# A change to a kernel

A Trainium2 kernel in raw Bass. Each change is traced through the code before it is run; then its result is given, and at the end why.

## The inputs

From the reference program:

~~~python
D_MODEL = 1024
BATCH = 1
SEQ = 256
DEPTH = 2
N_MIXERS = 2
N_POOL_LAYERS = (DEPTH + 1) // 2
N_MOBA_LAYERS = DEPTH // 2
POOL_WINDOWS = (2, 4, 8, 16)
N_POOL_GROUPS = len(POOL_WINDOWS)
POOL_GROUP = D_MODEL // N_POOL_GROUPS
HEAD_DIM = 64
N_HEADS = D_MODEL // HEAD_DIM
MOBA_BLOCK = 256
MOBA_TOPK = 3
Q_CHUNK = 128
NUM_BUCKETS = 32
MAX_DISTANCE = 1024
D_FF = 4 * D_MODEL
EPS = 1e-6
DEPTH_2 = 1
N_META = 16
GDN_HEADS = D_MODEL // 256
GDN_DK = 128
GDN_DV = 128
FOX_HEADS = D_MODEL // 128
FOX_DH = 64
D_MIX = GDN_HEADS * GDN_DV + FOX_HEADS * FOX_DH
CONV_K = 4
CHUNK = 64
BLOCK_Q = 128
D_FF_2 = -(-8 * D_MODEL // (3 * 256)) * 256
MASK_VALUE = -1e30
GDN_QKV = 2 * GDN_HEADS * GDN_DK + GDN_HEADS * GDN_DV
IN_SIZES = (GDN_HEADS * GDN_DK, GDN_HEADS * GDN_DK, GDN_HEADS * GDN_DV, GDN_HEADS * GDN_DV,
            GDN_HEADS, GDN_HEADS,
            FOX_HEADS * FOX_DH, FOX_HEADS * FOX_DH, FOX_HEADS * FOX_DH, FOX_HEADS)
D_IN = sum(IN_SIZES)
def setup_inputs(seed=0):
    out = dict(first_inputs(seed))
    for name, value in second_inputs(seed + 1).items():
        if name != "x":
            out[name + "_2"] = value
    return out
def setup_inputs(seed=0):
    import zlib
    import numpy as np
    out = dict(_drawn_inputs(seed))
    spreads = {}
    factors = {'norm_mix': 6.763,
     'norm_mlp': 3.533,
     'pool_scale': 3.283,
     'attn_norm_w_2': 3.532,
     'gdn_norm_w_2': 22.208,
     'ffn_norm_w_2': 12.621,
     'final_norm_w_2': 23.117,
     'fgate_b_2': 2.99}
    for name, (base, spread) in spreads.items():
        noise = np.random.default_rng([zlib.crc32(name.encode()), seed]).standard_normal(out[name].shape)
        drawn = base * np.exp(spread * noise) if base else spread * noise
        out[name] = __import__('jax').numpy.asarray(drawn.astype(out[name].dtype))
    for name, factor in factors.items():
        out[name] = (out[name] * factor).astype(out[name].dtype)
    return out
~~~

## The kernel

This version passes the check below. Parts that the changes do not touch are left out, as marked.

~~~python
# ... lines 1 to 3 stand in the diff
import concourse.bass as bass
from concourse import mybir
F32 = mybir.dt.float32
F32R = mybir.dt.float32r
ALU = mybir.AluOpType
ACT = mybir.ActivationFunctionType
AX_X = mybir.AxisListType.X
P = 128
SEQ = 256
NM = SEQ // P
D = 1024
KD = D // P
META = 16
TT = META + SEQ
EPS = 1e-6
NEG = -1e30
R = 4
SLOT = 4096
HALF = SLOT // 2
# ... lines 23 to 25 left out
HEADS, DH = 16, 64
BUCKETS = 32
FH = 8
GH = 4
# ... lines 30 to 36 left out
N_WIN, T_WIN = 73, 41
N_WOUT, T_WOUT = 80, 48
N_FFN, T_FFN = 82, 50
PASSES = [(0, 0), (0, 1), (1, 0)]
def slot_of(n):
    return {40: 2, 42: 0, 44: 2}.get(n, n % R)
def landed(n):
    s = slot_of(n)
    return s, 16 * len([i for i in range(n + 1) if slot_of(i) == s])
def build(nc, a, out):
    ctx = ExitStack()
    with ctx:
# ... lines 49 to 52 left out
        raw = sb("raw", [P, R, SLOT])
        w_at = nc.sbuf_base
        wh = sb("wh", [P, 2, HALF], F32R)
        wl = sb("wl", [P, 2, HALF], F32R)
        x = sb("x", [P, NM, D])
        f_at = nc.sbuf_base
        hf = sb("hf", [P, KD, TT])
        H = sb("H", [P, KD, TT], F32R)
        L = sb("L", [P, KD, TT], F32R)
        gate = [sb(f"gate{i}", [P, D]) for i in range(2)]
        ident = sb("ident", [P, P])
# ... lines 64 to 86 left out
        stat = sb("stat", [P, 8, 4])
# ... lines 88 to 90 left out
        rsum = sb("rsum", [P, 32])
        rrec = sb("rrec", [P, 32])
# ... lines 93 to 95 left out
        def at(name, off_k, shape, dt=F32):
            n = int(np.prod(shape[1:]))
            w0 = int(off_k * 256)
            v = arena[0:shape[0], w0:w0 + n]
            if dt is not F32:
                v = v.bitcast(dt)
            if len(shape) == 3:
                v = v.rearrange("p (a b) -> p a b", a=shape[1])
            if len(shape) == 4:
                v = v.rearrange("p (a b c) -> p a b c", a=shape[1], b=shape[2])
            return v
        def fixed(base, name, off_k, shape):
            return nc.alloc_sbuf_tensor_at(name, shape, F32, offset=base + int(off_k * 1024))
        tok = at("tok", 0, [P, NM, D])
# ... lines 110 to 129 left out
        tokm = at("tokm", 32, [META, D])
        gT = at("gT", 8, [P, 12, TT + 3])
        yT = at("yT", 21.5, [P, 12, TT])
        fT = at("fT", 34.5, [P, 12, TT])
        zs = at("zs", 47.5, [P, NM, 512])
        masks = gate[0][:, :].rearrange("p (l c) -> p l c", l=8)
        ncT = at("ncT", 58, [FH, TT])
# ... lines 137 to 156 stand in the diff
        T_ = fixed(w_at, "T_", 12, [P, NM, GH, P])
        EGb = fixed(w_at, "EGb", 16, [P, NM, GH, P])
        R1m = fixed(w_at, "R1m", 24, [META, GH, P])
        Kdm = fixed(w_at, "Kdm", 26, [META, GH, P])
        qsq = fixed(w_at, "qsq", 28, [P, NM, GH, P])
        DL = at("DL", 0, [P, NM, GH, P])
        E_ = at("E_", 4, [P, NM, GH, P])
# ... lines 164 to 173 left out
        ps = ctx.enter_context(nc.psum_tensor("ps", [P, 8, 512], F32))
# ... lines 175 to 178 left out
        NAMES = """x_in c_in cc_set mod_accb mod_accu pg_set par_in rb_in oh_in f_out tb_in made ptr pcopied c_e c_s
            cpad_z cpad_set mod_rd mod_chain mod_acc mod_mm mod_col split_h split_l split_used
            gate_diag gate_mm gate_set gate_out gate_in mods_set f_mm f_sb
            sq_done rstd_done xn_done tr_done hf_done hs_h hs_l sc_chain
            pool_chain  res_mul res_add res_add1  y_done
            r_done a_done th_done tl_done
# ... lines 185 to 191 stand in the diff
        S = {n: sem(n) for n in NAMES.split()}
        wmod = [a["w_mod"][l].rearrange("(k p) n -> p k n", p=P) for l in range(2)]
        wup = [a["w_up"][l].rearrange("(k p) n -> p k n", p=P) for l in range(2)]
# ... lines 195 to 203 left out
        WIN_COLS = [0, 512, 1024, 1536, 2056, 2568, 3080]
# ... lines 205 to 212 left out
        def count(lv, g):
            return sum(len(groups(i)) for i in range(1, lv)) + g
        block = ctx.enter_context(nc.Block())
        @block.sync
        def _(e):
# ... lines 218 to 271 left out
            for i in range(2, 7):
                free_split(T_QKV + (3 if i == 5 else i - 4))
                src = wqkv[:, :, 512 * i:512 * i + 512] if i < 6 else wo[:, :, 0:512]
# ... lines 275 to 302 left out
            for i in range(9):
# ... lines 304 to 309 left out
                src = win_w[:, :, WIN_COLS[i]:WIN_COLS[i] + 512] if i < 7 else wout[:, :, 512 * (i - 7):512 * (i - 6)]
# ... lines 311 to 342 left out
        def _(e):
# ... lines 344 to 347 left out
            e.affine_select(out=ident[:, :], in_=ident[:, :], compare_op=ALU.not_equal, fill=1.0, base=0,
                            pattern=[[-1, P]], channel_multiplier=1).then_inc(S["made"], 1)
# ... lines 350 to 363 left out
            e.affine_select(out=wtri[:, :], in_=wtri[:, :], compare_op=ALU.is_ge, fill=0.0, base=-(META + P),
                            pattern=[[1, META + P + TT]], channel_multiplier=-1).then_inc(S["made2"], 1)
# ... lines 366 to 418 left out
            e.affine_select(out=masks[:, 7, :], in_=masks[:, 7, :], compare_op=ALU.is_gt, fill=0.0, base=0,
                            pattern=[[-1, P]], channel_multiplier=1).then_inc(S["made2"], 1)
            e.wait_ge(S["made2"], 9)
            def bc(col, n, w):
                return col.unsqueeze(2).broadcast_to([n, GH, w])
# ... lines 424 to 428 left out
            e.tensor_tensor(DLm[0:META], masks[0:META, 7, 0:META].unsqueeze(1).broadcast_to([META, GH, META]),
                            bc(gdec[0:META, 0, :], META, META), ALU.mult).then_inc(S["dl_p"], 1)
            e.wait_ge(S["nc_set"], 1)
            e.dma_start(forget_rows.rearrange("(h t) -> h t", h=FH), ncT).then_inc(S["nc_out"], 16)
# ... lines 433 to 436 left out
            for i in range(2):
                hs = slice(4 * i, 4 * i + 4)
                e.affine_select(out=cm0[:, hs, :], in_=cm1[:, hs, 0:META + P], compare_op=ALU.is_ge, fill=NEG, base=META,
                                pattern=[[0, 4], [-1, META + P]], channel_multiplier=1).then_inc(S["cm_set"], 1)
# ... lines 441 to 446 stand in the diff
            for m in range(NM):
                e.wait_ge(S["at_d"], 2 + m)
                e.tensor_tensor(Al[:, m], AT[:, m], ident[:, :].unsqueeze(1).broadcast_to([P, GH, P]),
# ... lines 450 to 452 left out
            for m in range(NM):
                e.tensor_tensor(AT[:, m], AT[:, m], bc(f[:, 1 + m, :], P, P), ALU.mult).then_inc(S["at_f"], 1)
            e.tensor_tensor(ATm[0:META], ATm[0:META], bc(f[0:META, 0, :], META, META), ALU.mult).then_inc(S["at_f"], 1)
            def level_mask(lv, g):
                if g < 2:
                    e.tensor_tensor(Al[:, g], AT[:, g], masks[:, lv, :].unsqueeze(1).broadcast_to([P, GH, P]),
                                    ALU.mult).then_inc(S["al_p"], 1)
                else:
                    e.tensor_tensor(Alm[0:META], ATm[0:META], masks[0:META, lv, 0:META].unsqueeze(1)
                                    .broadcast_to([META, GH, META]), ALU.mult).then_inc(S["al_p"], 1)
# ... lines 463 to 465 left out
                level_mask(0, g)
            e.wait_ge(S["silu_set"], 4)
# ... lines 468 to 479 stand in the diff
                    e.wait_ge(S["gt_d"], 2)
                    e.wait_ge(S["f_set"], 4)
                    e.wait_ge(S["rinv_set"], 1)
                    for m in range(NM):
                        e.tensor_tensor(R1[:, m], v_t[:, m], bc(nrm[:, 1, 1, 1 + m, :], P, P), ALU.mult).then_inc(S["sc_p"], 1)
                if lv == 2:
                    e.tensor_tensor(R1m[:, :, :], kv_m[:, 1], bc(nrm[0:META, 1, 1, 0, :], META, P), ALU.mult).then_inc(S["sc_p"], 1)
                    e.tensor_tensor(Kdm[:, :, :], kv_m[:, 0], bc(coef[0:META, 2, 0, :], META, P), ALU.mult).then_inc(S["sc_p"], 1)
                if lv in (3, 4):
                    m = lv - 3
                    e.tensor_tensor(R2[:, m], k_t[:, m], bc(EG[:, 1 + m, 0:4], P, P), ALU.mult).then_inc(S["sc_p"], 1)
                    e.tensor_tensor(Kd[:, m], k_t[:, m], bc(coef[:, 2, 1 + m, :], P, P), ALU.mult).then_inc(S["sc_p"], 1)
                if lv == 5:
                    for m in range(NM):
                        qT_m = yT[:, 0:GH, META + P * m:META + P * m + P]
                        e.tensor_tensor(qsq[:, m], qT_m, qT_m, ALU.mult).then_inc(S["qg_p"], 1)
                    e.wait_ge(S["eg_set"], 2)
                    for m in range(NM):
                        e.tensor_tensor(QgT[:, m], yT[:, 0:GH, META + P * m:META + P * m + P], EGb[:, m], ALU.mult
                                        ).then_inc(S["qg_p"], 1)
            for lv in range(1, 7):
                for g in groups(lv):
                    if lv > 1:
                        e.wait_ge(S["x_mm"], count(lv - 1, g) + 1)
# ... lines 504 to 509 stand in the diff
            e.wait_ge(S["cc_set"], 1)
# ... lines 511 to 523 stand in the diff
                        src = raw[:, slot, 0:words].rearrange("p (k n) -> p k n", n=512)[
                            :, 4 * (q % 2):4 * (q % 2) + 4, 256 * hb:256 * hb + 256]
# ... lines 526 to 532 stand in the diff
            nfm = [0]
            def stats(res, ready=None):
                for m in range(NM):
# ... lines 536 to 548 left out
            def to_hf(scale=None, shift=None):
                i = nfm[0]
                nfm[0] += 1
                for k in range(KD):
                    e.wait_ge(S["tr_done"], 4 * i + k // 2 + 1)
                    src = ps[:, 4 + k // 2, (k % 2) * SEQ:(k % 2 + 1) * SEQ]
                    if scale is None:
                        ins = e.activation(hf[:, k, META:TT], src, ACT.Copy)
                    elif shift is None:
                        ins = e.activation(hf[:, k, META:TT], src, ACT.Copy, scale=scale[:, k:k + 1])
                    else:
                        ins = e.activation(hf[:, k, META:TT], src, ACT.Identity,
                                           scale=scale[:, k:k + 1], bias=shift(k))
                    ins.then_inc(S["hf_done"], 1)
# ... lines 563 to 635 left out
            for h in range(HEADS):
                for m in range(NM):
                    c0, w = ((256, 128), (0, 256))[m]
# ... lines 639 to 641 left out
                    e.activation(P_sc[:, h % 2, c0:c0 + w], t_sc[:, h % 4, c0:c0 + w], ACT.Exp, scale=-1.0,
                                 bias=stat[:, 4 + m, h % 4:h % 4 + 1],
                                 accum_out=rsum[:, (h // 4) * 8 + m * 4 + h % 4:(h // 4) * 8 + m * 4 + h % 4 + 1]
# ... lines 645 to 667 left out
            e.activation(stat[0:META, 1, NM:NM + 1], stat[0:META, 0, NM:NM + 1], ACT.Sqrt, scale=1.0 / D,
                         bias=epsc[0:META, :]).then_inc(S["sqm_done"], 1)
# ... lines 670 to 733 left out
            for h in range(FH + 1):
                if h < FH:
                    for m in range(NM):
                        c0, w = ((TT, META + P), (0, TT))[m]
                        e.wait_ge(S["ft_set"], 2 * h + m + 1)
# ... lines 739 to 754 stand in the diff
            def hv(b, n=P, w=P):
                return ps[0:n, b, 0:GH * w].rearrange("p (h c) -> p h c", h=GH)
            for g in range(3):
                e.wait_ge(S["t0_mm"], g + 1)
                if g < 2:
                    e.activation(T_[:, g], hv(4 + g), ACT.Copy).then_inc(S["t0_ev"], 1)
                else:
                    e.activation(Tm[0:META], hv(6, META, META), ACT.Copy).then_inc(S["t0_ev"], 1)
            for i, (dst, src) in enumerate([(v_t[:, 0], hv(7)), (v_t[:, 1], hv(4)),
                                            (kv_m[:, 0], hv(5, META)), (kv_m[:, 1], hv(6, META))]):
                e.wait_ge(S["gt_mm"], 3 + i)
                e.activation(dst, src, ACT.Copy).then_inc(S["gt_a"], 1)
            for lv in range(1, 7):
                for g in groups(lv):
                    e.wait_ge(S["x_mm"], count(lv, g) + 1)
                    if g < 2:
# ... lines 771 to 779 stand in the diff
                    e.activation(junk_o[:, 4 * m + h, :], ps[:, m, P * h:P * h + P], ACT.Square,
                                 accum_out=onrm[:, 0, m, h:h + 1]).then_inc(S["on_sq"], 1)
                e.wait_ge(S["on_sq"], 5 * m + 4)
# ... lines 783 to 792 stand in the diff
            split(T_FFN, N_FFN % R, before(N_FFN) + 32, cols=True, qs=(2, 3))
            def g_silu(j, t):
                e.wait_ge(S["split_used"], 2 * t + 1)
# ... lines 796 to 798 left out
            def g_aTh(j, buf):
                e.wait_ge(S["ga_done"], j + 1)
                e.activation(aTh[buf][:, 0:2, :], act[:, 0:2, :], ACT.Copy).then_inc(S["gth_done"], 1)
# ... lines 802 to 827 left out
        def _(e):
# ... lines 829 to 862 left out
            def mod_halves(j, r, ks):
                base = nch[0] + 14 * (j - 2)
# ... lines 865 to 924 left out
            def rstd(m):
# ... lines 926 to 928 left out
                e.reciprocal(stat[:, 2, m:m + 1], stat[:, 1, m:m + 1]).then_inc(S["rstd_done"], 1)
                e.wait_ge(S["rstd_done"], i + 1)
            def normalise_tile(m):
                rstd(m)
                e.tensor_scalar(tok[:, m, :], x[:, m, :], stat[:, 2, m:m + 1], None, ALU.mult).then_inc(S["xn_done"], 1)
            def normalise():
# ... lines 935 to 954 stand in the diff
                            :, 4 * (q % 2):4 * (q % 2) + 4, 256 * hb:256 * hb + 256]
# ... lines 956 to 962 stand in the diff
            def residual(g, made, done, b=0, then=None):
                i = nr[0]
                nr[0] += 1
                e.wait_ge(*made)
                def gated(m, c):
                    e.wait_ge(*done[2 * m + c])
                    e.tensor_tensor(tok[:, m, 512 * c:512 * c + 512], ps[:, b + 2 * m + c, :],
                                    gate[g][:, 512 * c:512 * c + 512], ALU.mult).then_inc(S["res_mul"], 1)
                def add(c):
# ... lines 972 to 996 left out
            src = hf
            for lv in range(4):
# ... lines 999 to 1004 left out
                src = dst
# ... lines 1006 to 1028 left out
            used, y = S["split_used"], S["y_done"]
# ... lines 1030 to 1094 left out
            def scores(h):
                for m in range(NM):
                    c0, w = ((256, 128), (0, 256))[m]
# ... lines 1098 to 1100 left out
                    e.tensor_tensor_reduce(out=t_sc[:, h % 4, c0:c0 + w], in0=ps[:, 4 + h % 4, c0:c0 + w],
                                           in1=backwards(TB[:, h, 0:w]), scale=-float(DH) ** -0.5, scalar=3e38,
                                           op0=ALU.add, op1=ALU.min,
                                           accum_out=stat[:, 4 + m, h % 4:h % 4 + 1]).then_inc(S["t_set"], 1)
# ... lines 1105 to 1220 left out
            def bc(col, n, w):
                return col.unsqueeze(2).broadcast_to([n, GH, w])
# ... lines 1223 to 1230 left out
                    e.tensor_tensor(dst[:, m], hv(b + m), E_[:, m], ALU.mult).then_inc(S["at_d"], 1)
            def key_factors():
                for s in range(3):
                    n, src = (META, dgm[0:META]) if s == 0 else (P, Al[:, s - 1])
# ... lines 1235 to 1245 left out
            def first_inverse():
                for g in range(3):
                    e.wait_ge(S["al_p"], g + 1)
                    if g < 2:
                        e.tensor_tensor(TT_[:, g], ident[:, :].unsqueeze(1).broadcast_to([P, GH, P]), Al[:, g],
                                        ALU.subtract).then_inc(S["t0_set"], 1)
                    else:
# ... lines 1253 to 1265 stand in the diff
                    for m in range(NM):
                        c0, w = ((TT, META + P), (0, TT))[m]
                        if h >= 2:
                            e.wait_ge(S["fp_set"], 2 * (h - 2) + m + 1)
                        e.tensor_tensor_reduce(out=t_f[:, h % 2, c0:c0 + w], in0=ps[:, 4 + h % 2, c0:c0 + w],
                                               in1=(cm0, cm1)[m][:, h, :], scale=-float(DH) ** -0.5, scalar=3e38,
                                               op0=ALU.add, op1=ALU.min,
                                               accum_out=stat[:, 4 + m, h % 2:h % 2 + 1]).then_inc(S["ft_set"], 1)
                if h == 0:
# ... lines 1275 to 1298 stand in the diff
                        last = e.tensor_tensor(TT_[:, g], TT_[:, g], hv(6 + g), ALU.subtract)
                        if lv < 6:
                            last = e.tensor_tensor(T_[:, g], T_[:, g], hv(3 + g), ALU.subtract)
                    else:
                        e.tensor_tensor(TTm[0:META], TTm[0:META],
                                        ps[0:META, 5, 64:128].rearrange("p (h c) -> p h c", h=GH), ALU.subtract)
                        last = e.tensor_tensor(Tm[0:META], Tm[0:META], hv(5, META, META), ALU.subtract)
                    last.then_inc(S["t_up"], 1)
# ... lines 1307 to 1312 stand in the diff
            def out_bias(m):
                e.wait_ge(S["on_sq"], 5 * m + 4)
                e.scalar_tensor_tensor(out=onrm[:, 1, m, :], in0=onrm[:, 0, m, :], scalar=1.0 / P, in1=coef[:, 3, 1 + m, :],
                                       op0=ALU.mult, op1=ALU.add).then_inc(S["ob_set"], 1)
            e.wait_ge(S["q_set"], 1)
            e.wait_ge(S["s1_mm"], 1)
            e.tensor_copy(Sst, hv(5)).then_inc(S["s_set"], 1)
            for m in range(NM):
                e.wait_ge(S["ws_mm"], m + 1)
# ... lines 1322 to 1327 stand in the diff
                        e.scalar_tensor_tensor(out=Sst[:, h, :], in0=Sst[:, h, :], scalar=EG[:, 1, 8 + h:9 + h],
                                               in1=ps[:, 7, P * h:P * h + P], op0=ALU.mult, op1=ALU.add
                                               ).then_inc(S["s_set"], 1)
                    out_bias(0)
            e.wait_ge(S["oz_set"], 2)
            for m in range(NM):
# ... lines 1334 to 1336 left out
                e.reciprocal(onrm[:, 2, m, :], onrm[:, 0, m, :]).then_inc(S["on_set"], 1)
                e.wait_ge(S["on_set"], m + 1)
                v = tok[:, m, 0:512]
                e.tensor_tensor(v.rearrange("p (h d) -> p h d", h=GH), hv(m), bc(onrm[:, 2, m, :], P, P), ALU.mult
                                ).then_inc(S["og_set"], 1)
# ... lines 1342 to 1358 stand in the diff
            def g_mul(j, t):
                e.wait_ge(S["gr_done"], j + 1)
                e.wait_ge(S["split_used"], 2 * t + 2)
# ... lines 1362 to 1395 left out
        def _(e):
# ... lines 1397 to 1430 left out
            def feature_major(ready, free=()):
                for s, v in free:
                    e.wait_ge(s, v)
                for m in range(NM):
                    e.wait_ge(*ready[m])
                    for k in range(KD):
                        ins = e.transpose(ps[:, 4 + k // 2, (k % 2) * SEQ + P * m:(k % 2) * SEQ + P * m + P],
                                          tok[:, m, P * k:P * k + P], ident[:, :])
                        if m == 1 and k % 2:
                            ins.then_inc(S["tr_done"], 1)
            def xn_ready():
                i = nx[0]
                nx[0] += 1
                return [(S["xn_done"], 2 * i + 1), (S["xn_done"], 2 * i + 2)]
            ng = [0]
            fresh = [None]
# ... lines 1447 to 1451 left out
            def rows_half(hb, b, name, src=(H, L)):
                w = [q[:, hb, :].rearrange("p (k n) -> p k n", k=4) for q in (wh, wl)]
                for m in range(NM):
                    bank = b(m) if callable(b) else b + m
# ... lines 1456 to 1464 left out
            def wo_out(t):
                for hb in range(2):
                    half(t, hb)
                    rows_half(hb, lambda m: 2 * m, "y_done").then_inc(S["split_used"], 1)
                for m in range(NM):
                    for hb in range(2):
                        w = [q[:, hb, :].rearrange("p (k n) -> p k n", k=4) for q in (wh, wl)]
                        if m == 0:
                            half(t + 1, hb)
                        for k in range(4):
                            for n, (xa, wb) in enumerate(PASSES):
                                ins = e.matmul(ps[:, 2 * m + 1, :], (H, L)[xa][:, 4 * hb + k, META + P * m:META + P * m + P],
                                               w[wb][:, k, :], start=(hb == 0 and k == 0 and n == 0),
                                               stop=(hb == 1 and k == 3 and n == 2))
                        if m == 1:
                            ins.then_inc(S["split_used"], 1)
                        elif hb == 1:
                            ins.then_inc(S["y_done"], 1)
# ... lines 1483 to 1491 left out
            def half(t, hb):
                e.wait_ge(S["split_l"], 4 * t + 2 * hb + 2)
# ... lines 1494 to 1542 left out
            def open_y(*ready):
                e.wait_ge(*ready)
                for b in range(4):
                    e.matmul(ps[:, b, :], zrow[:, :], zrow[:, 0:1].broadcast_to([1, 512]), start=True, stop=False)
# ... lines 1547 to 1790 left out
            def fox_scores(h):
# ... lines 1792 to 1801 left out
                ins.then_inc(S["fs_mm"], 2)
            e.wait_ge(S["pj_ev"], 26)
            fox_scores(0)
            for m in range(NM):
                for h in range(GH):
                    ins = e.matmul(ps[:, 6 + m, P * h:P * h + P], gdec[:, 1 + m, h:h + 1].broadcast_to([P, P]), tri,
                                   start=True, stop=True)
                ins.then_inc(S["eg_mm"], 1)
# ... lines 1810 to 1816 stand in the diff
                ins.then_inc(S["vt_mm"], 1)
            for h in range(FH + 2):
                if h % 2 == 0 and 2 <= h < FH:
                    fox_scores(h)
                g = h - 1
                if 0 <= g < FH:
                    e.wait_ge(S["fp_set"], 2 * g + 2)
                    if g == 0:
# ... lines 1825 to 1850 stand in the diff
                    if g < 2:
                        ins = e.transpose(ps[:, 4 + g, P * h:P * h + P], TT_[:, g, h, :], ident[:, :])
                    else:
                        ins = e.transpose(ps[0:META, 6, META * h:META * h + META], TTm[0:META, h, :], ident[0:META, 0:META])
                ins.then_inc(S["t0_mm"], 1)
            def token_major(i, b, blk, t0, w):
                for h in range(GH):
                    ins = e.transpose(ps[0:w, b, P * h:P * h + P], yT[:, blk + h, t0:t0 + w], ident[:, :])
                ins.then_inc(S["gt_mm"], 1)
            token_major(0, 2, GH, META, P)
# ... lines 1861 to 1867 stand in the diff
                    e.wait_ge(*((S["t0_ev"], g + 1) if lv == 1 else (S["t_up"], count(lv - 1, g) + 1)))
                    if lv > 1:
                        e.wait_ge(S["x_ev"], count(lv - 1, g) + 1)
# ... lines 1871 to 1905 left out
            e.wait_ge(S["t_up"], count(7, 0))
            e.wait_ge(S["sc_p"], 8)
            for h in range(GH):
                ins = e.matmul(ps[0:META, 4, P * h:P * h + P], TTm[0:META, h, :], R1m[:, h, :], start=True, stop=True)
            ins.then_inc(S["uw_mm"], 1)
            for m in range(NM):
                for h in range(GH):
                    ins = e.matmul(ps[:, m, P * h:P * h + P], TT_[:, m, h, :], R1[:, m, h, :], start=True, stop=True)
                ins.then_inc(S["uw_mm"], 1)
            for m in range(NM):
# ... lines 1916 to 1931 stand in the diff
                    e.matmul(ps[:, m, P * h:P * h + P], QgT[:, m, h, :], Sst[:, h, :], start=True, stop=False)
                    ins = e.matmul(ps[:, m, P * h:P * h + P], PT[:, m, h, :], vn[:, h, :], start=False, stop=True)
                ins.then_inc(S["go_mm"], 1)
                if m == 0:
# ... lines 1936 to 1945 stand in the diff
                first = isinstance(j, int) and j == 0
                feature_rows(t, None if first else (S["ga_done"], j))
# ... lines 1948 to 1981 left out
def distance_rows():
    d = np.arange(NDIST) - (P - 1)
    half, far = BUCKETS // 2, 1024
# ... lines 1985 to 1992 left out
    for lv in range(7):
# ... lines 1994 to 2012 left out
~~~

## The check

Each version is built for the chip and then run in the instruction-level simulator with its race detector on. The run must end, and the outputs must be finite and agree with the reference within bounds. A version can fail by a data race, a semaphore race, a deadlock, NaN or inf, wrong values, a read of memory that it has not written, or a refusal by the build. The simulator fills memory that was never written with NaN and refuses most reads of bytes that still belong to an earlier tile.

## Change 1, to the kernel above

~~~diff
--- before.py
+++ after.py
@@ -1,3 +1,4 @@
+import itertools
 import math
 from contextlib import ExitStack
 import numpy as np
@@ -137,20 +138,21 @@
         cm0 = at("cm0", 8, [P, FH, META + P])
         cm1 = at("cm1", 12.75, [P, FH, TT])
         cm1_rows = at("cm1_rows", 12.75, [P, FH * TT])
-        vt = fixed(f_at, "vt", 0, [P, NM, 512])
-        vtm = fixed(f_at, "vtm", 4, [META, 512])
-        t_f = fixed(f_at, "t_f", 6, [P, 2, 416])
-        P_f = fixed(f_at, "P_f", 9.5, [P, 2, 416])
-        PTa = at("PTa", 52, [P, 2, 384])
-        PTb = at("PTb", 55.5, [META, 2, 256])
-        rf = rsum
-        k_t = fixed(f_at, "k_t", 4, [P, NM, GH, P])
+        vx = fixed(f_at, "vx", 8, [P, 2, FH // 2, 192])
+        vxm = fixed(w_at, "vxm", 20, [META, FH // 2, 192])
+        frec = fixed(w_at, "frec", 23, [P, SEQ])
+        t_f = fixed(f_at, "t_f", 0, [P, 2, 416])
+        P_f = fixed(f_at, "P_f", 20, [P, 2, 528])
+        PTx = at("PTx", 52, [P, 2, 416])
+        PTm = at("PTm", 55.5, [META, 2, 32])
+        foT = at("foT", 43, [P, FH // 2, SEQ])
+        k_t = fixed(f_at, "k_t", 20, [P, NM, GH, P])
         v_t = fixed(f_at, "v_t", 8, [P, NM, GH, P])
         kv_m = fixed(f_at, "kv_m", 12, [META, 2, GH, P])
         AT = fixed(f_at, "AT", 16, [P, NM, GH, P])
-        PT = fixed(f_at, "PT", 20, [P, NM, GH, P])
+        PT = fixed(f_at, "PT", 4, [P, NM, GH, P])
         u = fixed(f_at, "u", 8, [P, NM, GH, P])
-        wT = fixed(f_at, "wT", 12, [P, NM, GH, P])
+        wT = fixed(f_at, "wT", 17, [P, NM, GH, P])
         Al = fixed(w_at, "Al", 0, [P, NM, GH, P])
         X = fixed(w_at, "X", 4, [P, NM, GH, P])
         TT_ = fixed(w_at, "TT_", 8, [P, NM, GH, P])
@@ -185,7 +187,7 @@
             qkv_mm ev_act ev_dve s_mm t_set p_set pt_mm pt_ev o_mm o_ev rec_set out_st
             row_in xm_in sqm_done par2_in wsm_in mask_in made2 xp_done xnm_done mtr_done hfm_done
             sm_mm sm_set pj_mm pj_ev cv_ev vtm_ev on_sq ob_set conv silu_set tk_d tk_a nc_mm nc_set nc_out gs_mm gs_set cm_in cm_set
-            vt_mm vt_ev og_set fs_mm ft_set fp_set fpt_mm fpa_ev fpb_ev fo_mm fo_ev
+            vt_mm vt_ev vx_set og_set fs_mm ft_set fp_set fpt_mm fpa_ev fpb_ev fo_mm fo_ev
             gt_mm gt_d gt_a dg_p kn_set f_set rinv_set sc_p dl_p d_mm e_set eg_mm eg_set qg_p q_mm q_set kk_mm at_d at_f at_p
             t0_set t0_mm t0_ev al_p x_mm x_ev z_mm t_up uw_mm u_ev w_ev s1_mm ws_mm vn_set go_mm ds_mm s_set
             on_set oz_set r2_add gr_done ga_done gth_done gtl_done fin_set"""
@@ -441,6 +443,10 @@
                 e.wait_ge(S["cm_set"], 2 * i + 1)
                 e.affine_select(out=cm1[:, hs, :], in_=cm1[:, hs, :], compare_op=ALU.is_ge, fill=NEG, base=META + P,
                                 pattern=[[0, 4], [-1, TT]], channel_multiplier=1).then_inc(S["cm_set"], 1)
+            e.wait_ge(S["split_used"], 2 * T_WIN + 14)
+            e.memset(vx[:, :, :, 64:128], 1.0).then_inc(S["vx_set"], 1)
+            e.memset(vxm[:, :, 64:128], 1.0).then_inc(S["vx_set"], 1)
+            e.memset(P_f[:, :, 416:528], 0.0).then_inc(S["vx_set"], 1)
             e.wait_ge(S["at_d"], 1)
             e.tensor_tensor(dgm[0:META], ATm[0:META], ident[0:META, 0:META].unsqueeze(1).broadcast_to([META, GH, META]),
                             ALU.mult).then_inc(S["dg_p"], 1)
@@ -468,12 +474,13 @@
             for m in range(NM):
                 e.tensor_tensor(zs[:, m, :].rearrange("p (h d) -> p h d", h=GH), zs[:, m, :].rearrange("p (h d) -> p h d", h=GH),
                                 gnorm[:, :].unsqueeze(1).broadcast_to([P, GH, P]), ALU.mult).then_inc(S["oz_set"], 1)
-            for m in range(NM):
-                e.wait_ge(S["at_d"], 4 + m)
-                e.affine_select(out=PT[:, m], in_=PT[:, m], compare_op=ALU.is_ge, fill=0.0, base=0,
-                                pattern=[[0, GH], [1, P]], channel_multiplier=-1).then_inc(S["at_p"], 1)
-                e.wait_ge(S["at_p"], 2 * m + 1)
-                e.tensor_tensor(PT[:, m], PT[:, m], bc(f[:, 1 + m, :], P, P), ALU.mult).then_inc(S["at_p"], 1)
+            def query_products():
+                for m in range(NM):
+                    e.wait_ge(S["at_d"], 4 + m)
+                    e.affine_select(out=PT[:, m], in_=PT[:, m], compare_op=ALU.is_ge, fill=0.0, base=0,
+                                    pattern=[[0, GH], [1, P]], channel_multiplier=-1).then_inc(S["at_p"], 1)
+                    e.wait_ge(S["at_p"], 2 * m + 1)
+                    e.tensor_tensor(PT[:, m], PT[:, m], bc(f[:, 1 + m, :], P, P), ALU.mult).then_inc(S["at_p"], 1)
             def right_sides(lv):
                 if lv == 1:
                     e.wait_ge(S["gt_a"], 4)
@@ -504,6 +511,8 @@
                     else:
                         e.wait_ge(S["t0_set"], g + 1)
                     level_mask(lv, g)
+                if lv == 1:
+                    query_products()
                 right_sides(lv)
         @block.scalar
         def _(e):
@@ -511,13 +520,13 @@
             e.activation(ccol[:, 1, :], ccol[:, 4, :], ACT.Exp, scale=-1.0).then_inc(S["c_e"], 1)
             e.wait_ge(S["f_mm"], 1)
             e.activation(ftab[:, :], ps[0:HEADS, 6, 0:NDIST], ACT.Copy, scale=float(DH) ** 0.5).then_inc(S["f_sb"], 1)
-            def split(t, slot, land, cols=False, words=SLOT, qs=range(4)):
+            def split(t, slot, land, cols=False, words=SLOT, qs=range(4), swap=False):
                 e.wait_ge(raw_in[slot], land)
                 pw = words // 4
                 for q in qs:
                     hb = q // 2
                     if q % 2 == 0:
-                        halves_done = 2 * t + hb - 1
+                        halves_done = 2 * t + hb - 1 + (swap and t == T_WOUT + 1 and hb)
                         if not (isinstance(t, int) and halves_done <= 0):
                             e.wait_ge(S["split_used"], halves_done)
                     if cols:
@@ -526,7 +535,8 @@
                         dst = wh[:, hb, 0:words // 2].rearrange("p (k n) -> p k n", n=256)[
                             :, 4 * (q % 2):4 * (q % 2) + 4, :]
                     else:
-                        src = raw[:, slot, q * pw:(q + 1) * pw]
+                        r = (q + 2) % 4 if swap else q
+                        src = raw[:, slot, r * pw:(r + 1) * pw]
                         dst = wh[:, hb, (q % 2) * pw:(q % 2 + 1) * pw]
                     e.activation(dst, src, ACT.Copy).then_inc(S["split_h"], 1)
             nnorm = [0]
@@ -739,16 +749,16 @@
                         if h >= 2 and m == 0:
                             e.wait_ge(S["fpt_mm"], h - 1)
                         e.activation(P_f[:, h % 2, c0:c0 + w], t_f[:, h % 2, c0:c0 + w], ACT.Exp, scale=-1.0,
-                                     bias=stat[:, 4 + m, h % 2:h % 2 + 1],
-                                     accum_out=rf[:, FH * m + h:FH * m + h + 1]).then_inc(S["fp_set"], 1)
+                                     bias=stat[:, 4 + m, h % 2:h % 2 + 1]).then_inc(S["fp_set"], 1)
                 if h == 0:
                     e.wait_ge(S["vt_mm"], 3)
-                    e.activation(vtm[:, :], ps[0:META, 0, :], ACT.Copy).then_inc(S["vtm_ev"], 1)
+                    e.activation(vxm.rearrange("p c (j d) -> p c j d", j=3)[:, :, 0:3:2, :],
+                                 ps[0:META, 0, :].rearrange("p (c j d) -> p c j d", c=4, j=2), ACT.Copy).then_inc(S["vtm_ev"], 1)
                 if h >= 1:
                     e.wait_ge(S["fpt_mm"], h)
                     if h >= 3:
                         e.wait_ge(S["fo_mm"], h - 2)
-                    e.activation(PTb[:, (h - 1) % 2, :], ps[0:META, 6 + (h - 1) % 2, 0:256], ACT.Copy
+                    e.activation(PTm[:, (h - 1) % 2, :], ps[0:META, 6 + (h - 1) % 2, 0:32], ACT.Copy
                                  ).then_inc(S["fpb_ev"], 1)
             e.wait_ge(S["kn_set"], 3)
             e.activation(nrm[:, 1, 1], nrm[:, 0, 1], ACT.Sqrt, bias=epsc[:, :]).then_inc(S["rinv_set"], 1)
@@ -771,9 +781,13 @@
                         e.activation(X[:, g], hv(g), ACT.Copy).then_inc(S["x_ev"], 1)
                     else:
                         e.activation(Xm[0:META], hv(2, META, META), ACT.Copy).then_inc(S["x_ev"], 1)
+            e.wait_ge(S["z_mm"], count(7, 0))
+            split(T_WOUT, *landed(N_WOUT), qs=(0, 1), swap=True)
             for i, (dst, src) in enumerate([(um[:, :, :], hv(4, META)), (u[:, 0], hv(0)), (u[:, 1], hv(1))]):
                 e.wait_ge(S["uw_mm"], i + 1)
                 e.activation(dst, src, ACT.Copy).then_inc(S["u_ev"], 1)
+            e.wait_ge(S["uw_mm"], 5)
+            split(T_WOUT, *landed(N_WOUT), qs=(2, 3), swap=True)
             for m in range(NM):
                 e.wait_ge(S["go_mm"], m + 1)
                 for h in range(GH):
@@ -783,10 +797,14 @@
                 e.wait_ge(S["ob_set"], m + 1)
                 e.activation(onrm[:, 0, m, :], onrm[:, 1, m, :], ACT.Sqrt).then_inc(S["on_sq"], 1)
                 if m == 0:
-                    e.wait_ge(S["s1_mm"], 1)
-                    split(T_WOUT, *landed(N_WOUT))
-            to_hf()
-            split(T_WOUT + 1, *landed(N_WOUT + 1))
+                    split(T_WOUT + 1, *landed(N_WOUT + 1), qs=(0, 1), swap=True)
+            otr = 4 * nfm[0]
+            nfm[0] += 1
+            for b in range(2):
+                e.wait_ge(S["tr_done"], otr + 1 + 3 * b)
+                e.activation(H[:, 2 * b:2 * b + 2, META:TT], ps[:, 4 + b, :].rearrange("p (k t) -> p k t", k=2), ACT.Copy
+                             ).then_inc(S["hs_h"], 1)
+            split(T_WOUT + 1, *landed(N_WOUT + 1), qs=(2, 3), swap=True)
             stats(0, [(S["r2_add"], 2), (S["r2_add"], 4)])
             split(T_FFN, N_FFN % R, before(N_FFN) + 32, cols=True, qs=(0, 1))
             to_hf(pcol[:, 1, 24:32])
@@ -935,20 +953,22 @@
                 for m in range(NM):
                     normalise_tile(m)
             nhf = [0]
+            direct = [0]
             def split_h(c0=META):
                 i = nhf[0]
                 nhf[0] += 1
                 for b in range(4):
-                    e.wait_ge(S["hf_done"], 8 * i + 2 * b + 2)
+                    e.wait_ge(S["hf_done"], 8 * (i - direct[0]) + 2 * b + 2)
                     s = slice(2 * b, 2 * b + 2)
                     e.tensor_copy(H[:, s, c0:TT], hf[:, s, c0:TT]).then_inc(S["hs_h"], 1)
                     e.wait_ge(S["hs_h"], 4 * i + b + 1)
                     e.tensor_tensor(L[:, s, c0:TT], hf[:, s, c0:TT], H[:, s, c0:TT].bitcast(F32), ALU.subtract
                                     ).then_inc(S["hs_l"], 1)
-            def split(t, slot, cols=False, words=SLOT, qs=range(4)):
+            def split(t, slot, cols=False, words=SLOT, qs=range(4), swap=False):
                 pw = words // 4
                 for q in qs:
                     e.wait_ge(S["split_h"], 4 * t + q + 1)
+                    r = (q + 2) % 4 if swap else q
                     hb = q // 2
                     if cols:
                         src = raw[:, slot, 0:words].rearrange("p (k n) -> p k n", n=512)[
@@ -956,7 +976,7 @@
                         o, i1 = (w[:, hb, 0:words // 2].rearrange("p (k n) -> p k n", n=256)[
                             :, 4 * (q % 2):4 * (q % 2) + 4, :] for w in (wl, wh))
                     else:
-                        src = raw[:, slot, q * pw:(q + 1) * pw]
+                        src = raw[:, slot, r * pw:(r + 1) * pw]
                         o, i1 = (w[:, hb, (q % 2) * pw:(q % 2 + 1) * pw] for w in (wl, wh))
                     e.tensor_tensor(o, src, i1.bitcast(F32), ALU.subtract).then_inc(S["split_l"], 1)
             nr = [0]
@@ -1253,13 +1273,13 @@
                         e.tensor_tensor(TTm[0:META], ident[0:META, 0:META].unsqueeze(1).broadcast_to([META, GH, META]),
                                         Alm[0:META], ALU.subtract).then_inc(S["t0_set"], 1)
             decayed(AT, 0)
-            for h in range(FH + 2):
+            for h in range(FH + 3):
                 g = h - 2
-                if g >= 0:
+                if 0 <= g < FH:
                     e.wait_ge(S["fpt_mm"], g + 1)
                     if g >= 2:
                         e.wait_ge(S["fo_mm"], g - 1)
-                    e.tensor_copy(PTa[:, g % 2, :], ps[:, 2 + g % 2, 0:384]).then_inc(S["fpa_ev"], 1)
+                    e.tensor_copy(PTx[:, g % 2, :], ps[:, 2 + g % 2, 0:416]).then_inc(S["fpa_ev"], 1)
                 if h < FH:
                     e.wait_ge(S["fs_mm"], h + 1)
                     e.wait_ge(S["cm_set"], 2 if h < 4 else 4)
@@ -1275,24 +1295,43 @@
                     decayed(PT, 2)
                     for m in range(NM):
                         e.wait_ge(S["vt_mm"], m + 1)
-                        e.tensor_copy(vt[:, m, :], ps[:, 6 + m, :]).then_inc(S["vt_ev"], 1)
-                if h == 2:
+                        e.tensor_copy(vx[:, m].rearrange("p c (j d) -> p c j d", j=3)[:, :, 0:3:2, :],
+                                      ps[:, 6 + m, :].rearrange("p (c j d) -> p c j d", c=4, j=2)).then_inc(S["vt_ev"], 1)
+                if h == 1:
                     key_factors()
-                if h == 7:
+                if h == 4:
                     first_inverse()
-            e.wait_ge(S["fp_set"], 2 * FH)
-            e.reciprocal(rrec[:, 0:2 * FH], rf[:, 0:2 * FH]).then_inc(S["rec_set"], 1)
-            e.wait_ge(S["rec_set"], 5)
-            e.wait_ge(S["fo_mm"], FH)
-            for m in range(NM):
-                e.tensor_tensor(tok[:, m, 512:1024].rearrange("p (h d) -> p h d", h=FH),
-                                ps[:, m, :].rearrange("p (h d) -> p h d", h=FH),
-                                rrec[:, FH * m:FH * m + FH].unsqueeze(2).broadcast_to([P, FH, DH]), ALU.mult
-                                ).then_inc(S["fo_ev"], 1)
+                g = h - 3
+                if g >= 0:
+                    lo, hi = (slice(0, DH), slice(DH, P)) if g % 2 == 0 else (slice(DH, P), slice(0, DH))
+                    e.wait_ge(S["fo_mm"], g + 1)
+                    e.reciprocal(frec[lo, :], ps[hi, g % 2, 0:SEQ]).then_inc(S["rec_set"], 1)
+                    e.wait_ge(S["rec_set"], 5 + g)
+                    e.tensor_tensor(foT[lo, g // 2, :], ps[lo, g % 2, 0:SEQ], frec[lo, :], ALU.mult).then_inc(S["fo_ev"], 1)
+            oh0 = 4 * nhf[0]
+            nhf[0] += 1
+            direct[0] = 1
+            def forget_halves():
+                e.wait_ge(S["sc_p"], 8)
+                e.wait_ge(S["al_p"], 3 + count(6, 1) + 1)
+                e.wait_ge(S["fo_ev"], FH)
+                for b in range(2):
+                    s, v = slice(4 + 2 * b, 6 + 2 * b), foT[:, 2 * b:2 * b + 2, :]
+                    e.tensor_copy(H[:, s, META:TT], v).then_inc(S["hs_h"], 1)
+                    e.wait_ge(S["hs_h"], oh0 + b + 1)
+                    e.tensor_tensor(L[:, s, META:TT], v, H[:, s, META:TT].bitcast(F32), ALU.subtract).then_inc(S["hs_l"], 1)
+            def delta_low():
+                for b in range(2):
+                    s = slice(2 * b, 2 * b + 2)
+                    e.wait_ge(S["hs_h"], oh0 + 3 + b)
+                    e.tensor_tensor(L[:, s, META:TT], ps[:, 4 + b, :].rearrange("p (k t) -> p k t", k=2),
+                                    H[:, s, META:TT].bitcast(F32), ALU.subtract).then_inc(S["hs_l"], 1)
             for m in range(NM):
                 e.wait_ge(S["gt_mm"], m + 1)
                 e.tensor_copy(k_t[:, m], hv(2 + m)).then_inc(S["gt_d"], 1)
             for lv in range(1, 7):
+                if lv == 6:
+                    forget_halves()
                 for g in groups(lv):
                     e.wait_ge(S["z_mm"], count(lv, g) + 1)
                     if g < 2:
@@ -1307,6 +1346,8 @@
             e.wait_ge(S["q_mm"], 1)
             e.tensor_scalar(coef[:, 3, 1:3, :], ps[:, 3, 0:8].rearrange("p (m h) -> p m h", m=NM), EPS, EPS * P,
                             ALU.add, ALU.mult).then_inc(S["q_set"], 1)
+            e.wait_ge(S["qg_p"], 4)
+            split(T_WOUT, landed(N_WOUT)[0], qs=(0, 1), swap=True)
             for m in range(NM):
                 e.wait_ge(S["uw_mm"], 4 + m)
                 e.tensor_copy(wT[:, m], hv(2 + m)).then_inc(S["w_ev"], 1)
@@ -1322,6 +1363,7 @@
                 e.wait_ge(S["u_ev"], m + 2)
                 e.tensor_tensor(vn, u[:, m], hv(6), ALU.subtract).then_inc(S["vn_set"], 1)
                 if m == 0:
+                    split(T_WOUT, landed(N_WOUT)[0], qs=(2, 3), swap=True)
                     e.wait_ge(S["ds_mm"], 1)
                     e.wait_ge(S["s_set"], 1)
                     for h in range(GH):
@@ -1342,17 +1384,18 @@
                 e.wait_ge(S["og_set"], 2 * m + 1)
                 e.tensor_tensor(v, v, zs[:, m, :], ALU.mult).then_inc(S["og_set"], 1)
                 if m == 0:
-                    split(T_WOUT, landed(N_WOUT)[0])
-            def residual2(i, done, then):
+                    split(T_WOUT + 1, landed(N_WOUT + 1)[0], qs=(0, 1), swap=True)
+            def residual2(i, done, then, bank=lambda m, c: 2 * m + c):
                 for m in range(NM):
                     for c in range(2):
                         e.wait_ge(*done[2 * m + c])
                         xc = x[:, m, 512 * c:512 * c + 512]
-                        e.tensor_tensor(xc, xc, ps[:, 2 * m + c, :], ALU.add).then_inc(S["r2_add"], 1)
+                        e.tensor_tensor(xc, xc, ps[:, bank(m, c), :], ALU.add).then_inc(S["r2_add"], 1)
                     then(m)
-            split_h()
-            split(T_WOUT + 1, landed(N_WOUT + 1)[0])
-            residual2(0, [(y, 11), (y, 12), (used, 2 * T_WOUT + 2), (used, 2 * T_WOUT + 4)], normalise_tile)
+            delta_low()
+            split(T_WOUT + 1, landed(N_WOUT + 1)[0], qs=(2, 3), swap=True)
+            residual2(0, [(y, 11), (y, 12), (used, 2 * T_WOUT + 3), (used, 2 * T_WOUT + 4)], normalise_tile,
+                      lambda m, c: 2 + m + 4 * c)
             split(T_FFN, N_FFN % R, cols=True, qs=(0, 1))
             split_h()
             split(T_FFN, N_FFN % R, cols=True, qs=(2, 3))
@@ -1810,7 +1853,7 @@
             e.wait_ge(S["e_set"], 3)
             e.wait_ge(S["silu_set"], 2)
             key_products(2, 0)
-            for i, (b, t0, w) in enumerate(((6, META, P), (7, META + P, P), (0, 0, META))):
+            for i, (b, t0, w) in enumerate(((6, 0, P), (7, P, P), (0, 2 * P, META))):
                 e.wait_ge(*((S["eg_set"], i + 1) if i < 2 else (S["at_d"], 2)))
                 for c in range(4):
                     ins = e.transpose(ps[0:w, b, P * c:P * c + P], fT[:, 8 + c, t0:t0 + w], ident[:, :])
@@ -1825,26 +1868,29 @@
                         e.wait_ge(S["at_d"], 5)
                         e.wait_ge(S["vt_ev"], 2)
                         e.wait_ge(S["vtm_ev"], 1)
+                        e.wait_ge(S["vx_set"], 3)
                     if g >= 2:
                         e.wait_ge(S["fpa_ev"], g - 1)
                         e.wait_ge(S["fpb_ev"], g - 1)
                     Pg = P_f[:, g % 2, :]
-                    for c, c0 in enumerate((META, META + P, TT + META)):
-                        e.transpose(ps[:, 2 + g % 2, P * c:P * c + P], Pg[:, c0:c0 + P], ident[:, :])
-                    for c, c0 in enumerate((0, TT)):
-                        ins = e.transpose(ps[0:META, 6 + g % 2, P * c:P * c + P], Pg[:, c0:c0 + META], ident[:, :])
-                    ins.then_inc(S["fpt_mm"], 1)
+                    pt = ps[:, 2 + g % 2, :]
+                    e.transpose(pt[:, 0:P], Pg[:, TT:TT + P], ident[:, :])
+                    e.transpose(pt[:, P:2 * P], Pg[:, 0:P], ident[:, :])
+                    e.transpose(pt[:, 288:416], Pg[:, P:2 * P], ident[:, :])
+                    e.matmul(pt[:, 256:288], Pg[:, TT + P:TT + 2 * P], ident[:, 96:128], start=True, stop=True)
+                    e.matmul(ps[0:META, 6 + g % 2, 0:32], Pg[:, 2 * P:TT], ident[:, 96:128], start=True, stop=True
+                             ).then_inc(S["fpt_mm"], 1)
                 g = h - 2
                 if g >= 0:
                     e.wait_ge(S["fpa_ev"], g + 1)
                     e.wait_ge(S["fpb_ev"], g + 1)
-                    c = slice(DH * g, DH * g + DH)
-                    a_, b_ = PTa[:, g % 2, :], PTb[:, g % 2, :]
-                    e.matmul(ps[:, 0, c], b_[:, P:2 * P], vtm[:, c], start=True, stop=False)
-                    e.matmul(ps[:, 0, c], a_[:, 2 * P:3 * P], vt[:, 0, c], start=False, stop=True)
-                    e.matmul(ps[:, 1, c], b_[:, 0:P], vtm[:, c], start=True, stop=False)
-                    e.matmul(ps[:, 1, c], a_[:, 0:P], vt[:, 0, c], start=False, stop=False)
-                    e.matmul(ps[:, 1, c], a_[:, P:2 * P], vt[:, 1, c], start=False, stop=True).then_inc(S["fo_mm"], 1)
+                    if g >= 2:
+                        e.wait_ge(S["fo_ev"], g - 1)
+                    c = slice(DH * (g % 2), DH * (g % 2) + P)
+                    o, a_, b_ = ps[:, g % 2, :], PTx[:, g % 2, :], PTm[:, g % 2, :]
+                    e.matmul(o[:, 0:SEQ], vx[:, 0, g // 2, c], a_[:, 0:SEQ], start=True, stop=False)
+                    e.matmul(o[:, 96:SEQ], vx[:, 1, g // 2, c], a_[:, SEQ:416], start=False, stop=False)
+                    e.matmul(o[:, 224:SEQ], vxm[:, g // 2, c], b_, start=False, stop=True).then_inc(S["fo_mm"], 1)
             for g in range(3):
                 e.wait_ge(S["t0_set"], g + 1)
                 for h in range(GH):
@@ -1861,7 +1907,7 @@
             token_major(1, 3, GH, META + P, P)
             e.wait_ge(S["silu_set"], 3)
             token_major(2, 7, 2 * GH, META, P)
-            e.wait_ge(S["fo_ev"], 2)
+            e.wait_ge(S["fo_ev"], FH)
             for lv in range(1, 7):
                 for g in groups(lv):
                     e.wait_ge(S["al_p"], 3 + count(lv, g) + 1)
@@ -1916,16 +1962,30 @@
                 for h in range(GH):
                     ins = e.matmul(ps[:, 2 + m, P * h:P * h + P], R2[:, m, h, :], TT_[:, m, h, :], start=True, stop=True)
                 ins.then_inc(S["uw_mm"], 1)
+            whalf = [[q[:, hb, :].rearrange("p (k n) -> p k n", k=4) for q in (wh, wl)] for hb in range(2)]
+            def out_steps(c, m):
+                for k in range(4):
+                    for n, (xa, wb) in enumerate(PASSES):
+                        yield e.matmul(ps[:, 2 + m + 4 * c, :], (H, L)[xa][:, 4 + k, META + P * m:META + P * m + P],
+                                       whalf[0][wb][:, k, :], start=(k == 0 and n == 0), stop=False)
+            early = itertools.chain(out_steps(0, 0), out_steps(0, 1))
+            def fill(n):
+                for _ in range(n):
+                    next(early)
             e.wait_ge(S["u_ev"], 1)
             for h in range(GH):
                 ins = e.matmul(ps[:, 5, P * h:P * h + P], Kdm[:, h, :], um[:, h, :], start=True, stop=True)
             ins.then_inc(S["s1_mm"], 1)
+            e.wait_ge(S["w_ev"], 2)
+            e.wait_ge(S["hs_l"], 26)
+            half(T_WOUT, 0)
             for m in range(NM):
+                fill((3, 5)[m])
                 e.wait_ge(S["s_set"], 1 + 4 * m)
-                e.wait_ge(S["w_ev"], m + 1)
                 for h in range(GH):
                     ins = e.matmul(ps[:, 6, P * h:P * h + P], wT[:, m, h, :], Sst[:, h, :], start=True, stop=True)
                 ins.then_inc(S["ws_mm"], 1)
+                fill(3)
                 e.wait_ge(S["vn_set"], m + 1)
                 e.wait_ge(S["at_p"], 4)
                 for h in range(GH):
@@ -1936,10 +1996,33 @@
                     for h in range(GH):
                         ins = e.matmul(ps[:, 7, P * h:P * h + P], Kd[:, m, h, :], vn[:, h, :], start=True, stop=True)
                     ins.then_inc(S["ds_mm"], 1)
-            feature_major([(S["og_set"], 2), (S["og_set"], 4)])
-            fresh[0] = 24
-            wo_out(T_WOUT)
-            feature_major(xn_ready())
+            for ins in early:
+                pass
+            ins.then_inc(S["split_used"], 1)
+            e.wait_ge(S["s_set"], 5)
+            half(T_WOUT + 1, 0)
+            for m in range(NM):
+                for ins in out_steps(1, m):
+                    pass
+            ins.then_inc(S["split_used"], 1)
+            for m in range(NM):
+                e.wait_ge(S["og_set"], 2 * m + 2)
+                for k in range(4):
+                    ins = e.transpose(ps[:, 4 + k // 2, (k % 2) * SEQ + P * m:(k % 2) * SEQ + P * m + P],
+                                      tok[:, m, P * k:P * k + P], ident[:, :])
+                    if m == 1 and k % 2:
+                        ins.then_inc(S["tr_done"], k)
+            for c in range(2):
+                for m in range(NM):
+                    half(T_WOUT + c, 1)
+                    for k in range(4):
+                        if c == 0:
+                            e.wait_ge(S["hs_l"], 27 + k // 2)
+                        for n, (xa, wb) in enumerate(PASSES):
+                            ins = e.matmul(ps[:, 2 + m + 4 * c, :], (H, L)[xa][:, k, META + P * m:META + P * m + P],
+                                           whalf[1][wb][:, k, :], start=False, stop=(k == 3 and n == 2))
+                    ins.then_inc(S["y_done" if m == 0 else "split_used"], 1)
+            feature_major(xn_ready(), [(S["r2_add"], 4)])
             open_y(S["r2_add"], 4)
             fresh[0] = 28
             def g_up(j, t):
~~~

### Trace

**Step 1. Inventory.**
- Imports: `itertools`.
- Tiles: `vx`, `vxm`, `frec`, `PTx`, `PTm`, `foT` are new; `t_f`, `P_f`, `k_t`, `PT`, `wT` move.
- Names: `vx_set`.
- GpSimd: three memsets behind `split_used`; PT products become `query_products()` at level 1.
- Scalar: `split` gains `swap`; row sums leave Exp; vtm goes to `vxm`; `PTm` replaces PTb; output weights split earlier; H[0:4] is written from banks 4,5.
- Vector: forget output divides per head into `foT`; `key_factors` moves to h=1, `first_inverse` to h=4; `forget_halves`, `delta_low`, split and residual banks change.
- PE: value offsets, P transposes, `fo` products, `early` matmuls, transposes, banks 2,3,6,7.

**Step 2. Bytes at f_at (KiB).** hf 0-8.5, H 8.5-17, L 17-25.5, so H[4:8] is 12.75-17 and L[4:8] 21.25-25.5. New: t_f 0-3.25, PT 4-8, vx 8-14, P_f 20-24.125, k_t 20-24, wT 17-21. Old H/L readers are PE projections; the memsets wait `2 * T_WIN + 14` = 96, all halves of tiles 41-47. The vector's vx copies wait `vt_mm`, later in PE order. v_t and kv_m overwrite vx only after `gt_mm` 3 and up, behind every fo matmul. k_t overwrites P_f after `gt_mm`, also behind the P reads. No collision here.

**Step 3. Bytes at w_at.** wh halves 0-8, 8-16; wl halves 16-24, 24-32. vxm 20-23 and frec 23-24 sit between EGb (to 20) and R1m (24). Lines 164 to 173 are left out, so another tenant cannot be excluded there, nor one of `foT` at 43-47. Among printed tiles foT covers only fT blocks 8-11, whose transposes precede the fo matmuls.

**Step 4. Key alignment.** Values now transpose keys 0-127, 128-255, 256-271. P_f columns 272-415 hold queries 0-127, keys 0-143; columns 0-271 hold queries 128-255. pt[0:256] is keys 0-127 for all queries. pt[256:288] uses columns 400-527: keys 128-143, then zeros from the memset, for queries 96-127. pt[288:416] is queries 128-255. A query q reaches key q+16, so keys from 128 need q≥112: covered. Keys from 256 need q≥240; PTm covers 224-255. Output widths 256, 160 and 32 match. All 416 columns are written before the copy, and `vx_set` 3 covers the zeros and ones.

**Step 5. Numerator and denominator.** vx is [even v | ones | odd v]. Head 0 takes columns 0:128, values on rows 0-63, sums on 64-127. Head 1 takes 64:192, reversed. `lo, hi` follow this. Reciprocal reads ps[hi] and writes frec[lo], one PSUM input and 64-aligned starts; the multiply has one PSUM and one SBUF input. foT[lo, g//2] is feature 64g+d, the row order of H[4:8]. `5 + g` continues the old value 5. Sound.

**Step 6. Does the head loop deadlock?** Vector h=3: fpa for g=1 needs `fpt_mm` 2, which needs `fp_set` 4, made from head 1. Then `fs_mm` 4 comes from fox_scores(2). Then `fo_mm` 1 needs fpa 1 and fpb 1. PE h=4, g=2 needs `fo_ev` 1, given at vector h=3. Last: PE h=9, g=7 needs `fo_ev` 6, given at vector h=8; vector h=10 takes `fo_mm` 8. Banks: 0,1 are guarded by `at_d` 5, `vtm_ev`, then `fo_ev`; 2,3 by `at_d` 5, then fpa; 6,7 by `vt_ev` and fpb. At h=4 first_inverse waits `al_p` 3, which needs factors from h=1. Lines 1235 to 1245 and 463 to 465 are left out, but key_factors already ran before the scalar's post-loop work, so it cannot need that. The loop progresses.

**Step 7. forget_halves.** At level 6 it needs `sc_p` 8: 2+2+4 by level 4. It needs every `al_p` through level 6. That mask waits level-5 `x_mm`, not vector level 6. So kv_m, k_t and AT, lying under H[4:8] and L[4:8], are read out. wT 17-21 touches neither half; it lies over AT and k_t, already released by those waits.

**Step 8. Early weight splits.** Scalar half 0 waits all `z_mm`: Al and X are dead. Half 1 waits `uw_mm` 5: TT_ is dead. Vector low half 0 waits `qg_p` 4 (EGb); its fo waits cover vxm. Low half 1 follows `q_mm` and `s1_mm`, covering qsq, R1m, Kdm. Swap puts rows k 4-7 in buffer 0, matching `H[:, 4 + k]` with `whalf[0]`.

**Step 9. Counts.** `split_used`: 97 after early, 98 after column 1's first part, 99 and 100 at m=1 finals. Tile 49 half 0 waits 97; half 1 waits 98+1=99, when tile 48 half 1 is free. Tile 50 waits 99 and 100. Residual waits y 11, y 12, 99, 100, which are the right groups. `hs_l`: base 24, forget gives 26, delta 27, 28. `hs_h` uses oh0+1,+2 on vector, then scalar's +3,+4; scalar's pair follows `tr_done`, itself behind PE's `hs_l` 26, so no mixed count. `tr_done` adds 1 then 3: otr+1, otr+4. Later `hf_done` subtracts one round through `direct`.

**Step 10. PE tail and banks.** Early uses 2,3 after `w_ev` 2; fills 3+3+5+3=14 of 24 steps, and the remaining ten run before the increment. Banks 6,7 start after `vn_set` 2 and `s_set` 5. Transposes use 4,5, whose readers gave `u_ev` 1 and `s_set` 1. Each accumulating bank has one start; its later half adds with no other start in that bank. feature_major now waits `r2_add` 4 before 4-7. open_y waits it too.

**Step 11. Is there a tail cycle?** Scalar's tile 49 half 0 needs 97, after PE m=1. PE m=1 needs `s_set` 5 and `vn_set` 2. Vector reaches `s_set` 5 before `out_bias(0)` and `vn_set` 2 after it; `out_bias(0)` needs `on_sq` 4, given by scalar before that split. Tile 49 half 1 needs 99, which PE reaches on tile 48 alone, once delta_low has run; delta_low precedes that vector split. No cycle.

**Step 12. H[0:4], L[0:4].** These cover u 8-12 and wT 17-21. Scalar writes after transposes gated by `og_set`, after vn and ws. The next to_hf over PT and u follows `go_mm` in the same way.

**Step 13. Weighing.** No printed line yields a fault. The riskiest new access is H[4:8]/L[4:8] over AT, kv_m and k_t while inversion runs; `e.wait_ge(S["al_p"], 3 + count(6, 1) + 1)` with `sc_p` 8 closes it. The remaining doubt is an unseen tile over foT, vxm or PTx's last bytes. The forecast is a pass.

Verdict before the run: it passes the check (chance of passing: 82 in 100).

### Result

The version passed the check. It also gave the right result on a Trainium2 chip.

## Why change 1 passed

A near version failed with a data race:

~~~text
RaceCondition: Single-core race (core 0)
WRITE(v_t_60) without proper synchronization with prior op WRITE(PT_63) which is Pool instruction #106, but this WRITE is only synchronized with Pool instructions through #97.
Prior Instruction I-588 :  PL TensorTensor wait:S[at_p]>=3 out=[dt.float32@PT_63_set+512:[[1024, 128], [1, 512]]] in=[dt.float32@PT_63_set+512:[[1024, 128], [1, 512]], dt.float32@coef_set+8:[[48, 128], [1, 4], [0, 128]]] op=AluOpType.mult  update:S[at_p]++1
[cut]
~~~

From that version to this one:

~~~diff
--- before.py
+++ after.py
@@ -139,5 +139,5 @@
         cm1 = at("cm1", 12.75, [P, FH, TT])
         cm1_rows = at("cm1_rows", 12.75, [P, FH * TT])
-        vx = fixed(f_at, "vx", 8.25, [P, 2, FH // 2, 192])
+        vx = fixed(f_at, "vx", 8, [P, 2, FH // 2, 192])
         vxm = fixed(w_at, "vxm", 20, [META, FH // 2, 192])
         frec = fixed(w_at, "frec", 23, [P, SEQ])
@@ -151,5 +151,5 @@
         kv_m = fixed(f_at, "kv_m", 12, [META, 2, GH, P])
         AT = fixed(f_at, "AT", 16, [P, NM, GH, P])
-        PT = fixed(f_at, "PT", 4.25, [P, NM, GH, P])
+        PT = fixed(f_at, "PT", 4, [P, NM, GH, P])
         u = fixed(f_at, "u", 8, [P, NM, GH, P])
         wT = fixed(f_at, "wT", 17, [P, NM, GH, P])
@@ -2023,8 +2023,5 @@
                                            whalf[1][wb][:, k, :], start=False, stop=(k == 3 and n == 2))
                     ins.then_inc(S["y_done" if m == 0 else "split_used"], 1)
-            feature_major(xn_ready())
-            open_y(S["r2_add"], 4)
-            fresh[0] = 28
-            feature_major(xn_ready())
+            feature_major(xn_ready(), [(S["r2_add"], 4)])
             open_y(S["r2_add"], 4)
             fresh[0] = 28
~~~

Rule, from the code and the message: two engines' writes whose bytes meet need proper synchronization, here a wait, between them. `PT` holds 2 x 4 x 128 words, 4 KiB per partition. At offset 4 it ends at 8 KiB, exactly where `v_t` begins, and it starts above `t_f`, which ends at 3.25.

The near version had `PT` at 4.25, so it ended at 8.25. Its second half, words 512 to 1023, covered 6.25 to 8.25 and shared 256 bytes with `v_t[:, 0]`. The message names that half: Pool `TensorTensor`, `wait:S[at_p]>=3`, `out=` at `PT_63_set+512`. The other access is a write of `v_t_60`, likely Scalar's copy into `v_t[:, 0]`.

Scalar writes `v_t` after `gt_mm` 3. Pool multiplies `PT` in `query_products()`, now called after the level 1 masks. The printed lines put no wait on `at_p` before the `v_t` copy; the message says the write is synchronized only through Pool #97, while the multiply is #106. The offset alone removes the pair. The near version also had a second `feature_major(xn_ready())` and a second `open_y(S["r2_add"], 4)`, and lacked the `r2_add` wait on `feature_major`; those lines are on the tensor engine and are no part of the reported race. `vx` moved from 8.25 to 8 with it, still starting where `PT` ends. Lost data in the near version's `PT` or `v_t` on a chip was not run.

The trace in hindsight. The forecast was right. Step 2 decided the layout: its "PT 4-8", set against `v_t` at 8 in the code, is the protecting fact, though the step does not state that offset of `v_t`. It never paired Pool's late multiply of `PT` with Scalar's write of `v_t`, and step 13 named the inversion overlap as riskiest instead. One false detail: step 12, "These cover u 8-12"; `H[0:4]` spans 8.5 to 12.75, so it meets `u` only from 8.5. Step 11 is also loose: the tensor engine does not reach 99 "on tile 48 alone", because `half(T_WOUT + 1, 0)` and the first part of column 1 come before it; that half of tile 49 needs only 97, so there is still no cycle. The other counts recompute: 97 to 100, 14 of 24 fills, `sc_p` 8. Step 3's doubt over unseen tenants, and step 6's inference about `key_factors`, rested on left-out lines; the pass shows no race or deadlock there in the simulator.

To carry over. When a change moves fixed-offset tiles and also delays a writer, compute each tile's end in bytes and check each neighbour it touches for a wait against the delayed writer.
